# A change to a kernel

A Trainium2 kernel in raw Bass. Each change is traced through the code before it is run; then its result is given, and at the end why.

## The inputs

From the reference program:

~~~python
D_MODEL = 1024
BATCH = 1
SEQ = 512
DEPTH = 1
CONV_CH = D_MODEL
CONV_K = 31
HEAD_DIM = 128
N_HEADS = D_MODEL // HEAD_DIM
DELTA_W = N_HEADS * HEAD_DIM
SHORT_CONV = 5
N_DIR = 2
CHUNK = 64
D_FF = -(-8 * D_MODEL // (3 * 256)) * 256
PLE_DIM = 256
NORM_EPS = 1e-6
LN_EPS = 1e-5
IN_SIZES = (CONV_CH, CONV_CH, DELTA_W, DELTA_W, DELTA_W, DELTA_W,
            N_DIR * N_HEADS, N_DIR * N_HEADS, D_MODEL, D_MODEL)
IN_TOTAL = sum(IN_SIZES)
POOL_WINDOWS = (2, 4, 8, 16)
POOL_WIDTH = D_MODEL // 2
POOL_GROUP = POOL_WIDTH // len(POOL_WINDOWS)
HEAD_DIM_2 = 64
N_HEADS_2 = (D_MODEL // 2) // HEAD_DIM_2
N_KV_HEADS = 2
ATTN_WIDTH = N_HEADS_2 * HEAD_DIM_2
KV_WIDTH = N_KV_HEADS * HEAD_DIM_2
WINDOW = 128
BLOCK = 128
ROPE_THETA = 500000.0
ROT_DIM = HEAD_DIM_2 // 4
MIX_WIDTH = POOL_WIDTH + ATTN_WIDTH
IN_WIDTH = POOL_WIDTH + ATTN_WIDTH + 2 * KV_WIDTH
D_FF_2 = 2816
EPS = 1e-6
NEG_INF = -1e30
_drawn_inputs = setup_inputs
def setup_inputs(seed=0):
    out = dict(first_inputs(seed))
    for name, value in second_inputs(seed + 1).items():
        if name != "x":
            out[name + "_2"] = value
    return out
def setup_inputs(seed=0):
    import zlib
    import numpy as np
    out = dict(_drawn_inputs(seed))
    spreads = {}
    factors = {'conv_dw_b': 5.456,
     'conv_ln_b': 8.0,
     'delta_norm_g': 3.019,
     'g_pl': 5.85,
     'sinks_2': 5.755,
     'ffn2_post_2': 3.535}
    for name, (base, spread) in spreads.items():
        noise = np.random.default_rng([zlib.crc32(name.encode()), seed]).standard_normal(out[name].shape)
        drawn = base * np.exp(spread * noise) if base else spread * noise
        out[name] = __import__('jax').numpy.asarray(drawn.astype(out[name].dtype))
    for name, factor in factors.items():
        out[name] = (out[name] * factor).astype(out[name].dtype)
    return out
~~~

## The kernel

This version passes the check below. Parts that the changes do not touch are left out, as marked.

~~~python
import numpy as np
import concourse.bass as bass
from concourse import mybir
from contextlib import ExitStack
F32 = mybir.dt.float32
F32R = mybir.dt.float32r
ALU = mybir.AluOpType
ACT = mybir.ActivationFunctionType
P = 128
T = 512
D = 1024
KT = D // P
FT = 2816 // P
KH = FT // 2
H = 8
HH = 4
NC = T // P
# ... lines 18 to 22 left out
LEVELS = 6
PT_ = 4
HD2 = 64
NB = T // P
# ... lines 27 to 32 left out
VEC = ["g_mix", "conv_b", "ln_g", "ln_b", "g_ffn", "g_pl", "g_plp", "g_final",
# ... lines 34 to 45 left out
    for lv in range(LEVELS):
# ... lines 47 to 55 left out
def mixer_table():
    perm = np.zeros((P, P), np.float32)
# ... lines 58 to 68 left out
        self.src, self.cols, self.at = [], [], {}
# ... lines 70 to 81 left out
def build(nc, a, out):
    ctx = ExitStack()
    with ctx:
        sems = {}
        def S(name):
            if name not in sems:
                sems[name] = ctx.enter_context(nc.semaphore(name))
            return sems[name]
# ... lines 90 to 120 left out
        ident = consts[:, C_ID:C_ID + P]
# ... lines 122 to 132 left out
        ktok = at("ktok", HH * T, shape=[P, HH, NC, P])
        vtok = at("vtok", HH * T, shape=[P, HH, NC, P])
# ... lines 135 to 137 left out
        J = 2 * HH
# ... lines 139 to 145 left out
        kb = at("kb", J * P, shape=[P, J, P])
        bv = at("bv", J * P, shape=[P, J, P])
        kt = at("kt", J * P, shape=[P, J, P])
# ... lines 149 to 158 left out
        yb_hi = at("yb_hi", KT * T, F32R, offset=D_OFF, shape=[P, KT, T])
        yb_lo = at("yb_lo", KT * T, F32R, offset=D_OFF + 16384, shape=[P, KT, T])
# ... lines 161 to 167 left out
        rsin = at("rsin", T)
# ... lines 169 to 172 left out
        perm, band = c2[:, 0:P], c2[:, P:3 * P]
# ... lines 174 to 176 left out
        zq = at("zq", 5 * T, shape=[P, 5, T])
        kz = at("kz", 2 * T, shape=[P, 2, T])
        qk2 = at("qk2", 4 * T, shape=[P, 4, T])
        rt = at("rt", 2 * T, shape=[P, 2, T])
        zv = at("zv", T)
        vt2 = at("vt2", T, shape=[P, NB, P])
# ... lines 183 to 192 left out
        pA = ctx.enter_context(nc.psum_tensor("pA", [P, J, P], F32))
        pB = ctx.enter_context(nc.psum_tensor("pB", [P, J, P], F32))
# ... lines 195 to 199 left out
        nb2 = pB[:, 0:HH, :].rearrange("p j c -> p (j c)")
# ... lines 201 to 240 left out
        for key in MIX:
# ... lines 242 to 248 left out
        def aux(key, reader):
            O.add(key, reader)
            AUX[key] = len(AUX)
# ... lines 252 to 274 left out
        for i in range(8):
            O.add(("do", i), "D")
        for i in range(8):
            O.add(("wo", i), "D")
        def ffn_outs(f):
            for m in range(FT):
                O.add(("fg" + f, m), "D")
                O.add(("fu" + f, m), "D")
            for m in range(KT):
                O.add(("fd" + f, m), "D" if f == "0" else "A")
        ffn_outs("0")
        for i in range(KT):
            O.add(("pg", i), "D")
        ffn_outs("1")
        MAUX = {2: [("rp", 3)], 8: [("rp", 4), ("yp", 3)], 11: [("yp", 2)], 14: [("yp", 1)]}
        O.add(("mk", 0), "D")
        O.add(("mv", 0), "D")
        O.add(("mq", 0), "D")
        aux(("rp", 0), "D")
        aux(("vt",), "A")
        O.add(("mq", 1), "D")
        aux(("rp", 1), "D")
        O.add(("mq", 2), "D")
        aux(("rp", 2), "D")
        for i, key in enumerate(MFILL):
            O.add(key, "D")
            for k in MAUX.get(3 * i + 2, []):
                aux(k, "D" if k[0] == "rp" else "A")
        aux(("yp", 0), "A")
        for i in range(KT):
            O.add(("mo", i), "A")
# ... lines 306 to 312 left out
        GAP = [16, 12, 4] + [A_, B_] * (LEVELS - 1) + [4, 5, 6, 6, 3]
        TAP = [0, 3, 0] + [0, 2] * 2 + [0, 3] * 3 + [0, 3, 4, 5, 6]
        NORM_AT = 8
        UNIT = 3 * KT
# ... lines 317 to 321 left out
        def wait(eng, name, value):
            if not isinstance(value, int) or value > 0:
                eng.wait_ge(S(name), value)
        def ev_wait(eng, key):
            o = O.at[key]
            eng.wait_ge(S("ev" + O.reader[o]), O.count(o))
        def unit_out(eng, key, n=None):
            eng.wait_ge(S("gemm"), (U.at[key] if n is None else n) + 1)
        def aux_out(eng, key):
            eng.wait_ge(S("aux"), AUX[key] + 1)
        def bank(key):
            return pg[:, O.at[key] % 2, :]
        def onb(h):
            return (trb, l2b)[h // 2 % 2][:, h % 2]
        def quad(ap, n=HH):
            return ap.rearrange("p (n c) -> p n c", n=n)
        pa2 = pA[:, :, :].rearrange("p (b h k) c -> p b h (k c)", b=2, h=2)
        pb2 = pB[:, :, :].rearrange("p (b h k) c -> p b h k c", b=2, h=2)
        pc2 = pC[:, :, :].rearrange("p (b k) c -> p b (k c)", b=2)
        def chunk(d, r):
            return r if d == 0 else NC - 1 - r
        def filler(R):
            name, i = (("gate", 4 * R) if R < 4 else ("z", 4 * (R - 4)) if R < 6 else ("co", 4 * (R - 6)))
            return [(name, i + f) for f in range(4)]
        def parts(R, g):
            q, end = sum(GAP[:g]), sum(GAP[:g + 1])
            while q < end:
                f = q // UNIT
                e = min(end, (f + 1) * UNIT)
                yield filler(R)[f], q - f * UNIT, e - f * UNIT
                q = e
        def filled(R, g):
            return [key for key, q, e in parts(R, g) if e == UNIT]
# ... lines 355 to 360 left out
        def _(sp):
# ... lines 362 to 366 left out
            def side(t, src, ready):
                sp.wait_ge(S(ready[0]), ready[1])
                sp.dma_start(tmps[t % 2][:], src).then_inc(S(f"side{t % 2}"), 16)
# ... lines 370 to 423 left out
        def _(pe):
            def begin(key):
                o = O.at[key]
                if o >= 2:
                    q = o - 2
                    pe.wait_ge(S("ev" + O.reader[q]), O.count(q))
                return pg[:, o % 2, :]
# ... lines 431 to 446 left out
            def unit(key, act=None, part=None, ready=None):
                n = U.at[key]
                if part is None or part[0] == 0:
                    pe.wait_ge(S("w_lo"), n + 1)
                    begin(key)
                ins = products(n, act or act_a(), KT, bank(key), w_tile, part, ready=ready)
                if part is None or part[1] == UNIT:
                    ins.then_inc(S("gemm"), 1)
            def column_sums(key, src, lhs=ones):
                pe.matmul(begin(key), lhs, src, start=True, stop=True).then_inc(S("aux"), 1)
# ... lines 457 to 467 left out
            def norm(nu):
# ... lines 469 to 471 left out
                wait(pe, "rstd", nu)
# ... lines 473 to 517 left out
            def qkv(half):
# ... lines 519 to 521 left out
                for hh in range(HH + 1):
# ... lines 523 to 537 left out
                    if hh:
                        pe.wait_ge(S("l2i"), h)
                        wait(pe, "qk_fin", 2 * (h - 1))
# ... lines 541 to 548 left out
                    if half and hh:
                        pe.wait_ge(S("on_r"), 1)
                        wait(pe, "on_g", hh - 1)
                        spread(nb2, ost[:, NC * (hh - 1):NC * hh]).then_inc(S("onf"), 1)
# ... lines 553 to 555 left out
                    if hh:
                        pe.wait_ge(S("qk_fin"), 2 * h)
                        wait(pe, "trc", 2 * (h - 1))
# ... lines 559 to 566 left out
                if half:
                    pe.wait_ge(S("vinv"), 1)
                    spread(begin(("var",)), nst[:, 1, 0:NC]).then_inc(S("aux"), 1)
# ... lines 570 to 585 left out
            def delta(R):
                half, r = divmod(R, NC)
                prob = [(j, j // HH, j % HH, chunk(j // HH, r)) for j in range(J)]
                wait(pe, "g_all", 1)
                wait(pe, "o_acc", R)
# ... lines 591 to 609 left out
                for lv in range(LEVELS):
                    pe.wait_ge(S("ls"), LEVELS * R + lv + 1)
                    if lv == 0:
                        wait(pe, "s_upd", (NC - 1) * half + r)
# ... lines 614 to 616 left out
                    pe.wait_ge(S("u_upd"), LEVELS * R + lv)
                    small(c0, ls[:, lv % 2], ub).then_inc(S("y"), 1)
# ... lines 619 to 621 left out
                    pe.wait_ge(S("ycp"), LEVELS * R + lv)
                    wait(pe, "tcp", (LEVELS - 1) * R + lv - 1)
                    small(c1, tb, yb).then_inc(S("uy"), 1)
                    gap(R, 2 * lv + 2)
                pe.wait_ge(S("u_upd"), LEVELS * (R + 1))
# ... lines 627 to 636 left out
                pe.wait_ge(S("ycp"), LEVELS * (R + 1))
                pe.wait_ge(S("tcp"), (LEVELS - 1) * (R + 1))
# ... lines 639 to 644 left out
                pe.wait_ge(S("kb"), R + 1)
# ... lines 646 to 650 left out
                pe.wait_ge(S("bv"), R + 1)
                pe.wait_ge(S("wtcp"), R + 1)
                wait(pe, "s_upd", (NC - 1) * half + r)
                for j in range(J):
                    ins = pe.matmul(pB[:, j, :], en[:, j, :], bv[:, j, :], start=True, stop=r == 0)
                    if r:
                        ins = pe.matmul(pB[:, j, :], kb[:, j, :], st[:, j, :], start=False, stop=True)
# ... lines 658 to 661 left out
                for j in range(J):
                    if r:
                        pe.matmul(pA[:, j, :], st[:, j, :], qd[:, j, :], start=True, stop=False)
                    ins = pe.matmul(pA[:, j, :], bv[:, j, :], et[:, j, :], start=r == 0, stop=True)
                ins.then_inc(S("o"), 1)
                if r < NC - 1:
                    pe.wait_ge(S("kt"), R + 1)
                    for j in range(J):
                        ins = pe.matmul(pC[:, j, :], kt[:, j, :], bv[:, j, :], start=True, stop=True)
                    ins.then_inc(S("s"), 1)
                gap(R, 17)
            qkv(0)
            for R in range(4):
# ... lines 675 to 679 left out
            for t in range(2):
                unit(("do", t), part=(0, UNIT // 2), ready=fresh("o"))
# ... lines 682 to 691 left out
            def ffn(f, nu, s):
                def step(i):
                    for j in range(4):
# ... lines 695 to 699 left out
                        else:
                            o = O.at[(nm, 2 + j // 2)]
                            pe.wait_ge(S("evD"), O.count(o - 2) - 4 + 4 * i)
# ... lines 703 to 724 left out
            for t in range(KT):
                if t == 1:
                    unit(("pg", t), part=(0, NORM_AT))
                    norm_out(3)
                unit(("pg", t), part=(NORM_AT, UNIT) if t == 1 else None, ready=None if t else fresh("pg"))
# ... lines 730 to 734 left out
            norm(6)
            norm_out(6)
            def rotate(i):
                if i == 0:
                    pe.wait_ge(S("in_c2"), 16)
                ev_wait(pe, ("mq", i - 1) if i else ("mk", 0))
                column_sums(("rp", i), zq[:, i], perm)
            def pooled(g):
                pe.wait_ge(S("wd"), PT_ - g)
                column_sums(("yp", g), wd[:, g], wpool[:, g])
            unit(("mk", 0), ready=fresh("mix"))
            norm(7)
            unit(("mv", 0), part=(0, NORM_AT))
            norm_out(7)
            unit(("mv", 0), part=(NORM_AT, UNIT))
            unit(("mq", 0))
            rotate(0)
            ev_wait(pe, ("mv", 0))
            dst = begin(("vt",))
            for c in range(NB):
                ins = pe.transpose(dst[:, c * P:(c + 1) * P], zv[:, c * P:(c + 1) * P], ident)
            ins.then_inc(S("aux"), 1)
            unit(("mq", 1))
            rotate(1)
            unit(("mq", 2))
            rotate(2)
            heads = (slice(0, HD2), slice(HD2, P))
            def scores(s):
                i, n = divmod(s, NB)
                pe.wait_ge(S("qk2"), i + 2)
                wait(pe, "smask", s - 1)
                k0 = 1 if n == 0 else 0
                pe.matmul(pa2[:, s % 2, :, k0 * P:2 * P], qk2[:, i, n * P:(n + 1) * P],
                          kz[:, :, (n - 1 + k0) * P:(n + 1) * P], start=True, stop=True).then_inc(S("scores"), 1)
            def turn(s):
                k0 = 1 if s % NB == 0 else 0
                pe.wait_ge(S("prob"), s + 1)
                wait(pe, "ptcp", s - 1)
                for h in range(2):
                    for kb_ in range(k0, 2):
                        ins = pe.transpose(pb2[:, s % 2, h, kb_, :], sm[:, s % 3, h, kb_ * P:(kb_ + 1) * P], ident)
                ins.then_inc(S("turn"), 1)
            def values(s):
                i, n = divmod(s, NB)
                k0 = 1 if n == 0 else 0
                pe.wait_ge(S("ptcp"), s + 1)
                if s == 0:
                    ev_wait(pe, ("vt",))
                if n == 0:
                    wait(pe, "oat", i - 1)
                for h in range(2):
                    for kb_ in range(k0, 2):
                        ins = pe.matmul(pc2[heads[h], i % 2, n * P:(n + 1) * P],
                                        vt2[:, n - 1 + kb_, heads[h]], ptb[:, s % 2, h, kb_, :],
                                        start=kb_ == k0, stop=kb_ == 1)
                ins.then_inc(S("values"), 1)
            for s in range(16 + 3):
                if s < 16:
                    scores(s)
                if 0 <= s - 2 < 16:
                    turn(s - 2)
                if 0 <= s - 3 < 16:
                    values(s - 3)
                if s < 15:
                    unit(MFILL[s // 3], part=(s % 3 * UNIT // 3, (s % 3 + 1) * UNIT // 3))
                for k in MAUX.get(s, []):
                    (rotate if k[0] == "rp" else pooled)(k[1])
            pooled(0)
            norm(8)
            norm_out(8)
            norm(9)
            norm_out(9)
            for t in range(KT):
                unit(("mo", t), ready=None if t else fresh("out"))
# ... lines 809 to 814 left out
        def _(act):
            def hi(n, i=0, cols=None):
# ... lines 817 to 820 left out
                act.activation(w_hi[:, n % 2, 0:c], w_raw[:, n % 4, 0:c], ACT.Copy).then_inc(S("w_hi"), 1)
            def after(key):
                n = U.at[key]
                unit_out(act, key)
                if n + 2 < N_UNITS:
                    hi(n + 2)
            def square(nu, t, src):
                if t == 0:
                    wait(act, "nsum", nu)
                    dst = acc[:]
                else:
                    wait(act, "add", AD[nu] + t - 2 if t > 2 else 0)
                    dst = sq[:, t % 2, :]
                act.activation(dst, src, ACT.Square).then_inc(S("sq"), 1)
# ... lines 835 to 838 left out
            def high_o(h):
                act.wait_ge(S("on_z"), h + 1)
                act.activation(a_hi[:, h], oT[:, h], ACT.Copy).then_inc(S("a_hi"), 1)
            act.wait_ge(S("in_p"), 16)
            act.activation(p_hi[:], praw[:], ACT.Copy).then_inc(S("p_hi"), 1)
# ... lines 844 to 848 left out
            for n in range(4):
                after(("pl", n))
                for q in range(2):
                    t = 2 * n + q
                    act.activation(ptile[:, t], bank(("pl", t)), ACT.Copy).then_inc(S("evA"), 1)
            act.wait_ge(S("in_g"), 16)
            root(0)
            for t in range(KT):
                act.wait_ge(S("hx"), t + 1)
                act.activation(a_hi[:, t], xin[:, t], ACT.Copy).then_inc(S("a_hi"), 1)
            act.wait_ge(S("evA"), 8)
            for t in range(KT):
                square(1, t, ptile[:, t])
            for t in range(KT):
                after(("glb", t))
                if t >= 2:
                    ev_wait(act, ("gla", t - 2))
                act.activation(tmps[t % 2][:], bank(("glb", t)), ACT.Sigmoid).then_inc(S("evA"), 1)
# ... lines 867 to 876 left out
            ev_wait(act, ("ab",))
            act.activation(gat[:, 1], gat[:, 1], ACT.Sigmoid).then_inc(S("gA"), 1)
            def decay_factors():
                aux_out(act, ("gc",))
                b = bank(("gc",))
                act.activation(gat[:, 2], quad(b[:, 0:64], NC), ACT.Copy).then_inc(S("gA"), 1)
                act.activation(gat[:, 4], quad(b[:, 64:128], NC), ACT.Copy).then_inc(S("evA"), 1)
                act.wait_ge(S("gA"), 5)
                act.activation(gat[:, 3], gat[:, 2], ACT.Exp).then_inc(S("gA"), 1)
                ev_wait(act, ("gc",))
# ... lines 887 to 889 left out
            def qkv(half):
                def padded(h, i):
# ... lines 892 to 896 left out
                    wait(act, "stap", SK * (3 * (h - 1) + i + 1))
                    act.activation(pad[:, i, SP_:SP_ + T], bank(key), ACT.Copy).then_inc(S("evA"), 1)
                    after(key)
                def silu(h, i):
# ... lines 901 to 903 left out
                    if i < 2:
                        act.wait_ge(S("silu"), 3 * h + i + 1)
                        wait(act, "l2s", h)
# ... lines 907 to 922 left out
                for hh in range(HH + 1):
# ... lines 924 to 933 left out
                    if half and hh == 2:
                        aux_out(act, ("mean",))
                        act.activation(acc[:], bank(("mean",)), ACT.Copy, scale=1.0 / D).then_inc(S("evA"), 1)
# ... lines 937 to 958 left out
                    if half and hh == HH:
                        act.wait_ge(S("vsum"), 1)
                        act.activation(nst[:, 0, 0:NC], nb[:, 0:NC], ACT.Sqrt, scale=1.0 / D, bias=eps_t[:, 3:4])\
                            .then_inc(S("vroot"), 1)
                    if hh:
                        if half and hh == 1:
                            act.wait_ge(S("bv"), 4)
                            act.wait_ge(S("kb"), 4)
                            act.wait_ge(S("kt"), 4)
                        for i, dst in enumerate((ktok, vtok)):
                            act.wait_ge(S("trp"), 2 * (h - 1) + i + 1)
                            act.activation(dst[:, hh - 1], quad(trb[:, i], NC), ACT.Copy).then_inc(S("trc"), 1)
            spilled = [0]
            CA = {1: (0, 1), 3: (2,), 5: (3,), 7: (4,), 9: (5,), 11: (6,), 15: (7,)}
            def gap(R, g):
# ... lines 974 to 978 left out
                for key in filled(R, g):
                    after(key)
                    if key[0] == "co":
                        continue
                    k = spilled[0]
                    spilled[0] += 1
                    if k < 2:
                        ev_wait(act, ("gla", 6 + k))
# ... lines 987 to 995 left out
                    act.activation(tmps[k % 2][:], bank(key), func).then_inc(S("evA"), 1)
                    if key[0] == "z" and key[1] < HH:
                        continue
                    ev_wait(act, key)
                    act.dma_start(dst, tmps[k % 2][:]).then_inc(S(f"spill{k % 2}"), 16)
            lo, hi_ = slice(0, W64), slice(W64, P)
            def delta(R):
                half, r = divmod(R, NC)
                act.wait_ge(S("pre"), 3 * R + 1)
                wait(act, "o", R)
# ... lines 1006 to 1011 left out
                wait(act, "ls", LEVELS * R)
                act.activation(lc[lo], en[lo, :, lo], ACT.Copy)
                act.activation(lc[hi_], en[hi_, :, hi_], ACT.Copy).then_inc(S("lc"), 1)
                gap(R, 0)
                gap(R, 1)
                for lv in range(1, LEVELS):
                    act.wait_ge(S("y"), LEVELS * R + lv + 1)
                    act.activation(yb[:], c0, ACT.Copy).then_inc(S("ycp"), 1)
# ... lines 1020 to 1023 left out
                act.activation(yb[hi_, HH:J], c0[hi_, HH:J], ACT.Copy).then_inc(S("ycp"), 1)
# ... lines 1025 to 1028 left out
                act.activation(kb[:, HH:J], pA[:, HH:J], ACT.Copy, scale=-1.0).then_inc(S("wtcp"), 1)
# ... lines 1030 to 1033 left out
                act.activation(bv[:, HH:J], pB[:, HH:J], ACT.Copy).then_inc(S("vcp"), 1)
# ... lines 1035 to 1040 left out
            for R in range(4, 8):
                if R == 6:
                    for t in range(KT):
                        act.wait_ge(S("ca"), t + 1)
                        act.activation(a_hi[:, t], cslot(t), ACT.Copy).then_inc(S("a_hi"), 1)
# ... lines 1046 to 1057 left out
            for t in range(KT):
                after(("do", t))
                act.wait_ge(S("yv"), t + 1)
                act.activation(yb_hi[:, t], ya[:, t], ACT.Copy).then_inc(S("yb_hi"), 1)
            def xset(s, t, g, nu):
                act.activation(a_hi[:, t], x[:, t], ACT.Copy, scale=v(g, t)).then_inc(S("a_hi"), 1)
                square(nu, t, x[:, t])
            for t in range(KT):
                after(("wo", t))
                ev_wait(act, ("wo", t))
                xset("ffn0", t, "g_ffn", 2)
            def ffn(f, nu, g, nu2):
                def step(i):
                    for q in range(2):
# ... lines 1072 to 1077 left out
                        act.wait_ge(S("evD"), dg + 4 * i)
# ... lines 1079 to 1083 left out
                        act.activation(h_hi[:, m] if isinstance(i, int) else
                                       h_hi[:, bass.ds(m, 1)].rearrange("p a n -> p (a n)"),
                                       tmp2[:], ACT.Copy).then_inc(S("h_hi"), 1)
# ... lines 1087 to 1092 left out
                for m in range(KT):
                    after(("fd" + f, 2 * m))
                    after(("fd" + f, 2 * m + 1))
                    if f == "0":
                        ev_wait(act, ("fd" + f, m))
                        xset("pg", m, g, nu2)
                    else:
                        act.activation(hb[:, m], bank(("fd" + f, m)), ACT.Copy).then_inc(S("evA"), 1)
                        ev_wait(act, ("fd" + f, m))
                        square(nu2, m, hb[:, m])
            def rope_tables():
                act.wait_ge(S("rope"), 1)
                act.activation(rsin[:], rcos[:], ACT.Sin).then_inc(S("rsin"), 1)
                act.wait_ge(S("rsin"), 1)
                act.activation(rcos[:], rpos[:].bitcast(F32), ACT.Sin, scale=-1.0, bias=gate_p[:, 58:59])\
                    .then_inc(S("rsin"), 1)
            ffn("0", 2, "g_pl", 3)
            for t in range(KT):
# ... lines 1111 to 1113 left out
                ev_wait(act, ("pg", t))
# ... lines 1115 to 1127 left out
                        xset(s, t, g, nu2)
            post(6, 0, "mix", "mix_pre", 7)
            after(("mk", 0))
            root(7)
            after(("mv", 0))
            after(("mq", 0))
            aux_out(act, ("vt",))
            act.activation(vt2[:], quad(bank(("vt",)), NB), ACT.Copy).then_inc(S("evA"), 1)
            after(("mq", 1))
            after(("mq", 2))
            def prob(s):
                k0 = P if s % NB == 0 else 0
                act.wait_ge(S("bias"), s + 1)
                for h in range(2):
# ... lines 1142 to 1145 left out
            def pt_copy(s):
                k0 = 1 if s % NB == 0 else 0
                act.wait_ge(S("turn"), s + 1)
                wait(act, "values", s - 1)
                act.activation(ptb[:, s % 2, :, k0:], pb2[:, s % 2, :, k0:], ACT.Copy).then_inc(S("ptcp"), 1)
            def pooled(g):
                aux_out(act, ("yp", g))
                act.activation(mo[:, g], bank(("yp", g)), ACT.Copy, scale=gate_p[:, 46 + g:47 + g])\
                    .then_inc(S("evA"), 1)
                ev_wait(act, ("yp", g))
# ... lines 1156 to 1171 left out
            for t in range(PT_):
                act.wait_ge(S("mh"), t + 1)
                act.activation(a_hi[:, t], mo[:, t], ACT.Copy).then_inc(S("a_hi"), 1)
            root(9)
            for t in range(PT_, KT):
                act.wait_ge(S("mh"), t + 1)
                act.activation(a_hi[:, t], mo[:, t], ACT.Copy).then_inc(S("a_hi"), 1)
            for t in range(KT):
                after(("mo", t))
                act.activation(hb2[:, t], bank(("mo", t)), ACT.Copy).then_inc(S("evA"), 1)
                ev_wait(act, ("mo", t))
# ... lines 1183 to 1187 left out
        def _(dve):
# ... lines 1189 to 1193 left out
            def after(key):
                if U.at[key] + 2 < N_UNITS:
                    lo(U.at[key] + 2)
            def recip(nu):
                dve.wait_ge(S("root"), nu + 1)
                wait(dve, "nout", nu)
# ... lines 1200 to 1212 left out
            def taps(count):
                for q in range(done_taps[0], min(done_taps[0] + count, len(TAPS))):
                    t, j = TAPS[q]
                    src, w = cpad[:, t, j:j + T], vec[:, t, len(VEC) + j:len(VEC) + j + 1]
                    if j == 0:
                        ev_wait(dve, ("gla", t))
# ... lines 1219 to 1248 left out
            for t in range(KT):
                after(("glb", t))
                unit_out(dve, ("gla", t))
                ev_wait(dve, ("glb", t))
                dve.tensor_tensor(cpad[:, t, CP:CP + T], bank(("gla", t)), tmps[t % 2][:], ALU.mult)\
                    .then_inc(S("evD"), 1)
# ... lines 1255 to 1269 left out
            dve.tensor_copy(gat[:, 1], ab[:, :, 16:32]).then_inc(S("evD"), 1)
# ... lines 1271 to 1289 left out
            def qkv(half):
                def short_taps(h, i):
# ... lines 1292 to 1301 left out
                    for j in range(SK):
                        src, w = pad[:, i, j:j + T], swt[:, i * H + h, j:j + 1]
# ... lines 1304 to 1349 left out
            def taken(key):
                name, t = key
                if name == "co":
                    unit_out(dve, key)
                    dve.wait_ge(S(f"side{t % 2}"), 16 * (t // 2 + 1))
                    dve.tensor_tensor(ya[:, t], bank(key), tmps[t % 2][:], ALU.mult).then_inc(S("evD"), 1)
                if name == "z" and t < HH:
                    ev_wait(dve, key)
# ... lines 1358 to 1374 left out
            def delta(R):
# ... lines 1376 to 1384 left out
                wait(dve, "o", R)
# ... lines 1386 to 1391 left out
                wait(dve, "vn", R)
# ... lines 1393 to 1405 left out
                dve.wait_ge(S("ls"), LEVELS * R + 1)
                i64 = id64.unsqueeze(1).to_broadcast([P, J, W64])
                dve.tensor_tensor(tb[:], i64, ls[:, 0], ALU.subtract)
                dve.wait_ge(S("y"), LEVELS * R + 1)
                dve.tensor_tensor(ub[:], i64, c0, ALU.subtract).then_inc(S("u_upd"), 1)
                for lv in range(1, LEVELS):
                    if lv > 1:
                        dve.wait_ge(S("tr"), (LEVELS - 1) * R + lv - 1)
                        dve.tensor_copy(tb[:], ctr).then_inc(S("tcp"), 1)
                    gap(R, 2 * lv + 1)
                    dve.wait_ge(S("uy"), (LEVELS - 1) * R + lv)
# ... lines 1417 to 1427 left out
                dve.wait_ge(S("tr"), (LEVELS - 1) * (R + 1))
# ... lines 1429 to 1439 left out
                for d in range(2):
                    c = chunk(d, r)
                    dst = oT[:, HH * half:HH * half + HH, c * P:(c + 1) * P]
                    src = pA[:, d * HH:d * HH + HH]
# ... lines 1444 to 1469 left out
            aux_out(dve, ("var",))
            dve.tensor_copy(rstd[:], bank(("var",))).then_inc(S("evD"), 1)
            ev_wait(dve, ("var",))
# ... lines 1473 to 1478 left out
            for h in range(HH, H + 1):
                if h < H:
                    scaled(h, onb(h))
                    dve.wait_ge(S(f"side{h % 2}"), 16 * (4 + (h - HH) // 2 + 1))
                    dve.tensor_tensor(oT[:, h], oT[:, h], tmps[h % 2][:], ALU.mult).then_inc(S("on_z"), 1)
                if h > HH:
                    low("o", h - 1, oT[:, h - 1])
            for t in range(KT):
                after(("do", t))
                unit_out(dve, ("do", t))
                dve.wait_ge(S(f"sgb{t % 2}"), 16 * (t // 2 + 1))
                dve.tensor_tensor(gst[:, t % 2], bank(("do", t)), gst[:, t % 2], ALU.mult).then_inc(S("evD"), 1)
                ev_wait(dve, ("do", t))
                dve.tensor_tensor(ya[:, t], ya[:, t], gst[:, t % 2], ALU.add).then_inc(S("yv"), 1)
                dve.wait_ge(S("yb_hi"), t + 1)
                dve.tensor_tensor(yb_lo[:, t], ya[:, t], yb_hi[:, t].bitcast(F32), ALU.subtract)\
                    .then_inc(S("yb_lo"), 1)
            for t in range(KT):
                after(("wo", t))
                unit_out(dve, ("wo", t))
                dve.wait_ge(S(f"side{t % 2}"), 16 * (6 + t // 2 + 1))
                dve.tensor_tensor(x[:, t], bank(("wo", t)), tmps[t % 2][:], ALU.add).then_inc(S("evD"), 1)
                low("ffn0", t, x[:, t], v("g_ffn", t))
            def ffn(f, nu, g):
                def step(i):
                    for q in range(2):
                        n = U.at[("fg" + f, q)]
                        du = O.at[("fu" + f, q)]
# ... lines 1507 to 1515 left out
                        dve.tensor_tensor(tmp1[:], bg, rstd[:], ALU.mult).then_inc(S("evD"), 1)
# ... lines 1517 to 1519 left out
                        wait(dve, "h_lo", FT * int(f) + q + 2 * i)
                        dve.tensor_tensor(tmp2[:], bu, rstd[:], ALU.mult).then_inc(S("evD"), 1)
                        lo(n + 3, i, U.cols[n + 3 + (4 * i if last else 0)])
                        dve.wait_ge(S("sil"), FT * int(f) + q + 1 + 2 * i)
                        dve.wait_ge(S("evD"), O.count(du) + 4 * i)
# ... lines 1525 to 1537 left out
                for m in range(KT):
# ... lines 1539 to 1543 left out
                    dve.tensor_tensor(x[:, m], bank(("fd" + f, m)), x[:, m], ALU.add).then_inc(S("evD"), 1)
# ... lines 1545 to 1562 left out
            for t in range(KT):
# ... lines 1564 to 1568 left out
                dve.tensor_tensor(tmps[t % 2][:], bank(("pg", t)), rstd[:], ALU.mult).then_inc(S("evD"), 1)
# ... lines 1570 to 1580 left out
            def post(nu, k, src, g, half_, s, g2):
                recip(nu)
                for t in range(KT + 1):
                    if t < KT:
                        q = KT * k + t
                        wait(dve, "xu", q - 1)
# ... lines 1587 to 1596 left out
            dve.memset(kz[HD2:P, 0], 0.0)
            dve.memset(win[:, :, 0:PW], 0.0).then_inc(S("uzero"), 1)
            dve.tensor_scalar(nsink[:], gate_p[:, 38:46].rearrange("p (h i) -> p i h", h=2), -1.0, None, ALU.mult)\
                .then_inc(S("nsink"), 1)
            dve.wait_ge(S("nsink"), 1)
            def rotated(i):
                dve.wait_ge(S("rsin"), 2)
                aux_out(dve, ("rp", i))
                wait(dve, "qk2", i)
                dve.tensor_tensor(rt[:, 0], zq[:, i], rcos[:], ALU.mult).then_inc(S("rt"), 1)
                dve.tensor_tensor(rt[:, 1], bank(("rp", i)), rsin[:], ALU.mult).then_inc(S("evD"), 1)
                ev_wait(dve, ("rp", i))
                if i:
                    dve.tensor_tensor(qk2[:, i - 1], rt[:, 0], rt[:, 1], ALU.add).then_inc(S("qk2"), 1)
                else:
                    for h, p_ in enumerate((slice(0, HD2), slice(HD2, P))):
                        ins = dve.tensor_tensor(kz[p_, h], rt[p_, 0], rt[p_, 1], ALU.add)
                    ins.then_inc(S("qk2"), 1)
            def evac(key, dst):
                unit_out(dve, key)
                dve.tensor_tensor(dst, bank(key), rstd[:], ALU.mult).then_inc(S("evD"), 1)
            def mixed(key):
                after(key)
                if key == ("mk", 0):
                    recip(7)
                name, i = key
                dst = {"mk": zq[:, 0], "mv": zv[:], "mq": zq[:, 1 + i] if name == "mq" else None,
                       "mu": up[:, i, PW:] if name == "mu" else None}[name]
                evac(key, dst)
            for key in MIX[:3]:
                mixed(key)
            rotated(0)
            mixed(("mq", 1))
            rotated(1)
            mixed(("mq", 2))
            rotated(2)
            def bias(s):
                i, n = divmod(s, NB)
                k0 = P if n == 0 else 0
                dve.wait_ge(S("scores"), s + 1)
                wait(dve, "turn", s - 2)
                y = sm[:, s % 3, :, k0:]
# ... lines 1639 to 1666 left out
                dve.tensor_tensor(wd[:, g, 0:16], tmp1[:, 0:16], u[:, 0:16], ALU.subtract).then_inc(S("wd"), 1)
                dve.wait_ge(S("wd"), PT_ - g)
            MEANS = {7: 3, 10: 2, 13: 1, 16: 0}
            for s in range(16 + 3):
                if s < 16:
                    bias(s)
                if 0 <= s - 1 < 16:
                    normed(s - 1)
                if s < 15 and s % 3 == 2:
                    mixed(MFILL[s // 3])
                for k in MAUX.get(s, []):
                    if k[0] == "rp":
                        rotated(k[1])
                if s in MEANS:
                    means(MEANS[s])
                if s >= 3 and (s - 3) % NB == NB - 1:
                    i = (s - 3) // NB
                    dve.wait_ge(S("values"), s - 2)
                    dve.tensor_copy(mo[:, PT_ + i], pc2[:, i % 2]).then_inc(S("oat"), 1)
# ... lines 1686 to 1699 left out
        def _(pool):
            def adds(nu):
                for t in range(1, NORMS[nu] - 1):
                    pool.wait_ge(S("sq"), SQ[nu] + t + 1)
                    wait(pool, "add", AD[nu] + t - 1)
                    pool.tensor_tensor(acc[:], acc[:], sq[:, t % 2, :], ALU.add).then_inc(S("add"), 1)
            def delta(R):
# ... lines 1707 to 1710 left out
                def level(lv):
                    pool.wait_ge(S("lc"), R + 1)
                    wait(pool, "y", LEVELS * R + lv - 1)
                    if lv == 2:
                        pool.wait_ge(S("u_upd"), LEVELS * R + 1)
                    q = C_LVL + lv * 2 * W64
                    mask = quad(consts[:, q:q + 2 * W64], 2).unsqueeze(2).to_broadcast([P, 2, HH, W64])
                    pool.tensor_tensor(ls[:, lv % 2].rearrange("p (d h) c -> p d h c", d=2),
                                       lc[:].rearrange("p (d h) c -> p d h c", d=2), mask, ALU.mult)\
                        .then_inc(S("ls"), 1)
                level(0)
                level(1)
                pool.wait_ge(S("et"), R + 1)
                for d in range(2):
# ... lines 1725 to 1747 stand in the diff
            pool.wait_ge(S("plf"), KT)
            ev_wait(pool, ("gla", KT - 1))
            t = KT - 1
            for j in range(CK):
                src, w = cpad[:, t, j:j + T], vec[:, t, len(VEC) + j:len(VEC) + j + 1]
                if j == 0:
                    pool.tensor_scalar(csum_in(t), src, w, v("conv_b", t), ALU.mult, ALU.add).then_inc(S("ptap"), 1)
                else:
                    b = (acc, rstd)[j % 2]
                    wait(pool, "ptap", j - 2)
                    pool.tensor_scalar(b[:], src, w, None, ALU.mult).then_inc(S("pprod"), 1)
# ... lines 1759 to 1768 left out
            for t in range(1, KT):
                wait(pool, "csum", t - 1)
                pool.tensor_tensor(acc[:], cslot(0) if t == 1 else acc[:], csum_in(t), ALU.add)\
                    .then_inc(S("csum"), 1)
            for t in range(1, KT):
                pool.wait_ge(S("cvs"), t + 1)
                wait(pool, "cva", t - 1)
# ... lines 1776 to 1781 left out
            for g in reversed(range(PT_)):
                ev_wait(pool, ("mu", g))
                wait(pool, "wd", PT_ - 1 - g)
                for q in range(g + 1):
                    src = up[:, g] if q == 0 else win[:, (q - 1) % 2]
# ... lines 1787 to 1826 left out
    w2, half = f["w_in_2"][0], D // 2
# ... lines 1828 to 1858 left out
~~~

## The check

Each version is built for the chip and then run in the instruction-level simulator with its race detector on. The run must end, and the outputs must be finite and agree with the reference within bounds. A version can fail by a data race, a semaphore race, a deadlock, NaN or inf, wrong values, a read of memory that it has not written, or a refusal by the build. The simulator fills memory that was never written with NaN and refuses most reads of bytes that still belong to an earlier tile. The race detector takes semaphore waits and drains, with what follows from them, as order. Queue order serves between TensorE's matmuls and transposes, except in the row-tile case below; on another engine it does not order a compute instruction's write after an earlier compute instruction's read, whatever the distance. It also counts as data races, when nothing orders them, two engines on one PSUM bank and 32-partition quadrant, reads included; two matmuls from different row tiles of one tiling mode into one bank and quadrant; and two Pool instructions in which different Q7 cores both read or both write the same 16 partitions, the cores being counted from each operand's start partition. A wait on an engine's compute instruction covers its earlier compute instructions. Most reads of SBUF or PSUM bytes last written under another tensor's name are refused, padding included.

## Change 1, to the kernel above

~~~diff
--- before.py
+++ after.py
@@ -1725,23 +1725,25 @@
                     s = slice(d * HH, d * HH + HH)
                     ins = pool.tensor_tensor(et[:, s], et[:, s], tri[d].unsqueeze(1).to_broadcast([P, HH, P]), ALU.mult)
                 ins.then_inc(S("etm"), 1)
+                level(2)
                 pool.wait_ge(S("eg"), R + 1)
                 for d in range(2):
                     s, c = slice(d * HH, d * HH + HH), chunk(d, r)
                     ins = pool.tensor_tensor(qd[:, s], qd[:, s], qT[:, :, c * P:(c + 1) * P], ALU.mult)
                 ins.then_inc(S("qdm"), 1)
+                level(3)
                 pool.wait_ge(S("g_k"), 1)
                 wait(pool, "s", (NC - 1) * half + r)
                 wait(pool, "vn", R)
-                level(2)
-                for dst, src, k, name, lv in ((kb, ktok, 3, "kb", 3), (bv, vtok, 1, "bv", 4), (kt, ktok, 4, "kt", 5)):
+                for dst, src, k, name, lv in ((kb, ktok, 3, "kb", 4), (bv, vtok, 1, "bv", 5), (kt, ktok, 4, "kt", 6)):
                     if name != "kb":
                         wait(pool, "o", R)
                     for d in range(2):
                         ins = pool.tensor_tensor(dst[:, d * HH:d * HH + HH], src[:, :, chunk(d, r), :], toks(k, d),
                                                  ALU.mult)
                     ins.then_inc(S(name), 1)
-                    level(lv)
+                    if lv < LEVELS:
+                        level(lv)
             pool.wait_ge(S("in_c"), 16)
             adds(0)
             adds(1)
~~~

### Trace

1. Inventory. Hunk part one adds `level(2)` after the `etm` increment: it writes `ls[:, 0]`, reads `lc` and a mask, waits `lc`, `y`, `u_upd`, and increments `ls`. Part two adds `level(3)` after `qdm`: it writes `ls[:, 1]`. Part three removes `level(2)` after the `s` and `vn` waits. Part four renumbers the tuple: `kb` is followed by level 4, `bv` by level 5, `kt` by 6, guarded with `if lv < LEVELS`.

2. Is the number of `ls` increments kept? `LEVELS = 6`. New order: 0, 1, etm, 2, qdm, 3, kb, 4, bv, 5, kt; lv = 6 is skipped. That is six increments per round, in ascending order. For R = 0 the values are 1..6, for R = 3 19..24, for R = 7 43..48. PE's `ls >= LEVELS * R + lv + 1` and ACT's `wait(act, "ls", LEVELS * R)` keep their meaning. The mask offset never passes level 5.

3. `level(2)` overwrites `ls[:, 0]`. Its readers are level 0's PE work, ended by y = 6R+1, and DVE's `tb[:]` subtraction from `ls[:, 0]`. The helper waits y >= 6R+1 and `u_upd >= LEVELS * R + 1`. DVE's `u_upd` increment sits on the `ub` instruction after the `tb` one, so the wait covers both. The removed distance from the `s` and `vn` waits gave no ordering for this slot: both concern earlier rounds. For R = 0 the waits are y 1 and u_upd 1, for R = 7 43 and 43.

4. `level(3)` overwrites `ls[:, 1]`, read by `small(c0, ls[:, lv % 2], ub)` at lv = 1, which increments y to 6R+2. The helper waits exactly that. Level 4 waits 6R+3 before `ls[:, 0]` (reader lv = 2), and level 5 waits 6R+4 before `ls[:, 1]` (reader lv = 3). Moving the calls leaves these numbers alone. Lines 619 to 621 are left out, so another read of `ls` there cannot be shown.

5. Can the earlier waits close a cycle? `level(2)` now precedes the wait for `eg` and the `qdm` increment. It needs u_upd = 6R+1, from DVE after ls = 6R+1 and y = 6R+1; level 0 is issued well before. The printed ACT path gives `lc` and then `ycp`, with no printed wait on `qdm`. A wait on `qdm` ahead of u_upd would hang, but `qd` is read by the output matmuls after all levels. The lines that wait for `qdm` are left out.

6. `level(3)` precedes `kb` and needs y = 6R+2. PE at lv = 1 waits ls 6R+2 (level 1, already issued) and u_upd 6R+1. Neither needs `kb` of this round: `pe.wait_ge(S("kb"), R + 1)` stands after the level loop. Level 4 before `bv` needs y = 6R+3, which needs lv = 1's `ycp`, `uy` and u_upd, plus ls = 6R+3: PE, ACT and DVE work. Level 5 before `kt` needs y = 6R+4 and ls 6R+4, which is given before `kb`. PE's wait for `kt` comes after the `o` increment of the round.

7. Do waits on the previous round circle back? For r > 0, PE at lv = 0 waits `s_upd` 3·half + r, which depends on the previous round's `s`, and that on its `kt`. Pool issues that `kt` at the end of the previous `delta`, ahead of this round's levels. Pool's `o >= R` wait follows level 4 and asks only for the previous round's output. At R = 0 it is zero and skipped. At R = 4 it is 4, given in round 3.

8. Were `ls` counts also covering other Pool work? Formerly ls = 6(R+1) implied `kt` done; now it implies `bv`, not `kt`. PE waits `kt` by name. At the second half ACT overwrites `ktok` and `vtok` only after `bv`, `kb` and `kt` reach 4, which are explicit. `lc` may be rewritten at ls 6R, after level 5's read. `qdm` work still precedes level 3, so ls = 6R+4 covers the `qT` reads. `et` and `etm` keep their place.

9. Are `kb`, `bv`, `kt` themselves safe? Their `vn`, `s` and `o` waits still precede their writes, and their reads of `ktok` and `vtok` still follow `g_k`. `level` does not read them. All operands are SBUF tensors used by Pool before, starting at partition 0, so neighbouring Pool instructions use the same core for each partition and PSUM is untouched.

10. Weighing. Nothing found fails. The riskiest new order is `level(3)` ahead of `kb`, where a hidden dependence of y = 6R+2 on `kb` or of u_upd on `qdm` would hang. The placement of PE's `kb` wait after the loop closes the first, and the late use of `qd` argues against the second. The rewrite of `ls[:, 0]` is closed by the `u_upd` wait in `level`. The forecast is a pass.

Verdict before the run: it passes the check (chance of passing: 88 in 100).

### Result

The version failed with a data race.

~~~text
RaceCondition: Single-core race (core 0)
WRITE(yb_lo_95) without proper synchronization with prior op WRITE(kt_83) which is Pool instruction #219, but this WRITE is only synchronized with Pool instructions through #218.
Prior Instruction I-15839 :  PL TensorTensor wait:S[o]>=7 out=[dt.float32@kt_83_set:[[1024, 128], [1, 512]]] in=[dt.float32@ktok_70_set+384:[[2048, 128], [512, 4], [1, 128]], dt.float32@gat_73_set+308:[[384, 128], [1, 4], [0, 128]]] op=AluOpType.mult 
Current Instruction I-14025 : DVE TensorTensor wait:S[yb_hi]>=7 out=[dt.float32r@yb_lo_95_set+3072:[[4096, 128], [1, 512]]] in=[dt.float32@ya_93_set+3072:[[4096, 128], [1, 512]], dt.float32@yb_hi_94_set+3072:[[4096, 128], [1, 512]]] op=AluOpType.subtract  update:S[yb_lo]++1
~~~

## Trying a fix

The current line is DVE's `yb_lo[:, 6]` subtraction (offset 3072 = 6 * 512). The prior one is Pool's #219, a product into `kt`: `o` >= 7 and the `ktok` offset 384 = 3 * 128 give R = 7, d = 0, chunk 3. The two buffers overlap. PE waits for `kt` only if `r < NC - 1`, so rounds 3 and 7 have no named wait by PE. Formerly level 5 followed `kt`, so PE's last wait, `ls` >= 48, covered it and everything downstream. The renumbered tuple puts level 5 after `bv`: #218, then `kt` as #219 outside every count. A repair can order `kt` before later reuse. Giving level 5 back to `kt` does so for all writers and for round 3 as well.

~~~diff
--- before.py
+++ after.py
@@ -1736,5 +1736,5 @@
                 wait(pool, "s", (NC - 1) * half + r)
                 wait(pool, "vn", R)
-                for dst, src, k, name, lv in ((kb, ktok, 3, "kb", 4), (bv, vtok, 1, "bv", 5), (kt, ktok, 4, "kt", 6)):
+                for dst, src, k, name, lv in ((kb, ktok, 3, "kb", 4), (bv, vtok, 1, "bv", 6), (kt, ktok, 4, "kt", 5)):
                     if name != "kb":
                         wait(pool, "o", R)
~~~

Level 6 after `bv` is skipped by the guard, and level 5 follows `kt`, so `ls` = 6(R + 1) again covers both `kt` products. Levels 2, 3 and 4 stay early, and six increments per round remain in ascending order. PE's last level waits for `kt` as in the passing kernel, so no new cycle arises. What remains is a left-out reuse that leaned on an intermediate `ls` count; the last count of the round covers all Pool work, which makes that unlikely. Chance of passing: 94 in 100.

The patched version passed the check.

The run confirms that level 5 after `kt` orders the reported pair; the patched version was not run on a chip. The patch cures the fault and gives up only the move of level 5 ahead of `kt`. "#219 outside every count" is false: `ins.then_inc(S(name), 1)` brings `kt` to 8, a count without a printed waiter. An untested alternative is a PE wait for `kt` >= R + 1 beside its `bv` wait. Round 3 was not isolated.

## Why change 1 failed

The deciding rule, from the check, is that two writes to the same bytes on different engines need an order made by semaphore waits or drains. Before the change, PE's wait for the round's last `ls` began that chain. The Trainium skill's overview calls unsynchronized access by parallel engines a real hazard, so a chip is exposed too. The long gap before t = 6 makes corruption improbable in practice (not run).

The trace in hindsight. Step 8 went wrong. It saw that `ls` = 6(R+1) "implies `bv`, not `kt`", then closed with "PE waits `kt` by name". That was assumed for every round. ACT's `act.wait_ge(S("kt"), 4)` reaches back to R = 3, and no printed wait on `kt` reaches R = 7. Running the last trip would have shown final Pool writes with no waiter.

The next question was who reuses those bytes. `yb_hi` and `yb_lo` are placed explicitly at `D_OFF` and `D_OFF + 16384`, which signals that they may lie over the delta buffers. No step visited these aliases. The exact address of `kt` is not printed, but the missing order is visible.

Step 9 checked only the waits before the `kt` write, not those after it. Step 10 therefore ranked a hang as the riskiest outcome. The counts in steps 2 to 7 hold, and the patched version keeps levels 2, 3 and 4 early.

To carry over. When an increment is moved ahead of a write it used to follow, list every waiter that relied on it to cover that write, and run the last trip of any guarded wait. Then check which later tensors are laid over the same bytes.
